# A change to a kernel

A Trainium2 kernel in Tile for eight cores. Each change is traced through the code before it is run; then its result is given, and at the end why.

## The inputs

From the reference program:

~~~python
D_MODEL = 1024
BATCH = 1
SEQ = 512
DEPTH = 1
HEAD_DIM = 64
N_HEADS_MOBA = 8
N_HEADS_DSA = 8
ROT_DIM = HEAD_DIM // 4
ROPE_THETA = 500000.0
MOBA_BLOCK = 256
MOBA_TOPK = 3
MOBA_Q_CHUNK = 16
IDX_HEADS = 8
IDX_DIM = 64
DSA_TOPK_MAX = 256
DSA_Q_CHUNK = 64
N_GROUPS = 4
EXPERTS_PER_GROUP = 8
N_EXPERTS = N_GROUPS * EXPERTS_PER_GROUP
EXPERT_TOPK = 2
D_EXPERT = 512
MOE_ROWS = 256
PLE_DIM = 256
RMS_EPS = 1e-6
A_W = N_HEADS_MOBA * HEAD_DIM
B_W = N_HEADS_DSA * HEAD_DIM
IQ_W = IDX_HEADS * IDX_DIM
IN_SPLITS = (A_W, A_W, A_W, B_W, B_W, B_W, IQ_W, IDX_DIM, IDX_HEADS, D_MODEL, D_MODEL)
IN_COLS = sum(IN_SPLITS)
kernel_name = "hybrid_moba_dsa_hiermoe_ple"
_drawn_inputs = setup_float32
def setup_float32(seed: int = 0) -> dict:
    key = jax.random.key(0)
    ks = jax.random.split(key, 20)
    f32 = jnp.float32
    nrm = lambda k, shape, fan_in: jax.random.normal(k, shape, f32) * (fan_in ** -0.5)
    gain = lambda k: 1.0 + 0.05 * jax.random.normal(k, (DEPTH, D_MODEL), f32)
    return {
        "x": jax.random.normal(ks[0], (BATCH, SEQ, D_MODEL), f32),
        "p": jax.random.normal(ks[1], (DEPTH, BATCH, SEQ, PLE_DIM), f32),
        "g_attn": gain(ks[2]),
        "w_in": nrm(ks[3], (DEPTH, D_MODEL, IN_COLS), D_MODEL),
        "w_br_a": nrm(ks[4], (DEPTH, A_W, D_MODEL), A_W),
        "w_br_b": nrm(ks[5], (DEPTH, B_W, D_MODEL), B_W),
        "w_out": nrm(ks[6], (DEPTH, D_MODEL, D_MODEL), D_MODEL),
        "g_ffn": gain(ks[7]),
        "w_grp": nrm(ks[8], (DEPTH, D_MODEL, N_GROUPS), D_MODEL),
        "b_grp": 0.01 * jax.random.normal(ks[9], (DEPTH, N_GROUPS), f32),
        "w_rt": nrm(ks[10], (DEPTH, D_MODEL, N_EXPERTS), D_MODEL),
        "b_rt": 0.01 * jax.random.normal(ks[11], (DEPTH, N_EXPERTS), f32),
        "w_gate": nrm(ks[12], (DEPTH, N_EXPERTS, D_MODEL, D_EXPERT), D_MODEL),
        "w_up": nrm(ks[13], (DEPTH, N_EXPERTS, D_MODEL, D_EXPERT), D_MODEL),
        "w_down": nrm(ks[14], (DEPTH, N_EXPERTS, D_EXPERT, D_MODEL), D_EXPERT),
        "g_ple": gain(ks[15]),
        "w_ple_gate": nrm(ks[16], (DEPTH, D_MODEL, D_MODEL), D_MODEL),
        "w_ple_proj": nrm(ks[17], (DEPTH, PLE_DIM, D_MODEL), PLE_DIM),
        "g_final": 1.0 + 0.05 * jax.random.normal(ks[18], (D_MODEL,), f32),
    }
def setup_float32(seed=0):
    import zlib
    import numpy as np
    out = dict(_drawn_inputs(seed))
    spreads = {}
    factors = {'b_grp': 11.523, 'b_rt': 4.321, 'g_ple': 6.316}
    for name, (base, spread) in spreads.items():
        noise = np.random.default_rng([zlib.crc32(name.encode()), seed]).standard_normal(out[name].shape)
        drawn = base * np.exp(spread * noise) if base else spread * noise
        out[name] = __import__('jax').numpy.asarray(drawn.astype(out[name].dtype))
    for name, factor in factors.items():
        out[name] = (out[name] * factor).astype(out[name].dtype)
    return out
def setup_inputs():
    return {k: jnp.asarray(v).astype(jnp.bfloat16) for k, v in setup_float32(0).items()}
~~~

## The kernel

This version passes the check below. Parts that the changes do not touch are left out, as marked.

~~~python
from contextlib import ExitStack
import numpy as np
import ml_dtypes
import concourse.bass as bass
from concourse import mybir
F32 = mybir.dt.float32
BF = mybir.dt.bfloat16
U32 = mybir.dt.uint32
I32 = mybir.dt.int32
ALU = mybir.AluOpType
ACT = mybir.ActivationFunctionType
AX = mybir.AxisListType
ENG = mybir.EngineType
GROUPS = [list(range(8))]
ALL = ("core_a", "core_b", "hbm")
NEG = -1.0e30
FLOOR = -1.0e29
EPS = 1e-6
CAP = 64
def input_shard_spec():
    return {
        "w_gate": (None, ALL, None, None),
        "w_up": (None, ALL, None, None),
        "w_down": (None, ALL, None, None),
    }
def _constants():
    p = np.arange(128)
    ident = np.eye(128)
# ... lines 29 to 51 left out
    ones = np.zeros((128, 128))
# ... lines 53 to 59 left out
    pair = (p[:, None] % 64 == p[None, :] % 64).astype(np.float64)
# ... lines 61 to 66 left out
    def pack(d, dt):
        off, o, arrs = {}, 0, []
        for k, v in d.items():
            off[k] = (o, v.shape[1])
            o += v.shape[1]
            arrs.append(np.asarray(v, dtype=np.float32))
        return np.concatenate(arrs, axis=1).astype(dt), off
    rot = np.concatenate([cos, sin], axis=1)[[*range(16), *range(64, 80)]].astype(ml_dtypes.bfloat16)
    return rot, pack(aparts, ml_dtypes.bfloat16), pack(parts, ml_dtypes.bfloat16), pack(fparts, np.float32)
def kernel(tc, ins, outs):
# ... lines 77 to 82 left out
    V, S, G, T = nc.vector, nc.scalar, nc.gpsimd, nc.tensor
    x_d = ins["x"][0]
    w_in = ins["w_in"][0]
    with tc.sbuf_pool(name="wts", bufs=1) as wp, \
            tc.sbuf_pool(name="rot", bufs=2) as rp, ExitStack() as phase, \
            tc.psum_pool(name="psx", bufs=1) as pxp, tc.psum_pool(name="ps", bufs=7) as pp:
        sb = phase.enter_context(tc.sbuf_pool(name="early", bufs=1))
        def ps(dt=F32, w=512, name="ps"):
            return pp.tile([128, w], dt, name=name, tag="ps")
        gate_on = [None]
        def load(out, in_):
            d = nc.sync.dma_start(out=out, in_=in_)
            if gate_on[0] is not None:
                tc.add_manual_dep(d.ins, gate_on[0].ins.name,
                                  mybir.DependencyInfo(mybir.DependencyClass.Sync, mybir.DependencyReason.DATA),
                                  reason="exchange first")
            return d
        def exchange(dst, src, stay=False, **pat):
            with tc.collective(replica_groups=GROUPS, shared_outs=[dst], sems=1) as cc:
                inc = cc.remote_dma_broadcast_einops(dst, src, remote_sem=cc.sems[0], **pat)
                cc.wait_inc(cc.sems[0], inc, acquire=[dst])
                trig = cc.last_trigger
            if not stay:
                gate_on[0] = trig
        def kp(ap):
            return ap.rearrange("(k p) f -> p k f", p=128)
        def warm(n, src=None):
            wps = ps(F32, 512, "warm")
            src = wsrc[:] if src is None else src
            for _ in range(n):
                T.matmul(wps[:], wsrc[:, 0:128], src, start=True, stop=True)
        spid = nc.sync.partition_id()
        vpid = nc.vector.partition_id()
        ca = wp.tile([128, ca_np.shape[1]], BF, name="ca")
        load(ca[:], ca_dram[:, :])
        grow1 = sb.tile([1, 1024], BF, name="grow1")
        load(grow1[:], ins["g_attn"][0:1, :])
        xt = [sb.tile([128, 1024], BF, name=f"xt{j}") for j in range(4)]
        for j in range(4):
            load(xt[j][:], x_d[j * 128:(j + 1) * 128, :])
        wikw = sb.tile([128, 8, 72], BF, name="wikw")
        load(wikw[:], kp(w_in[:, 3584:3656]))
        rot = wp.tile([128, 2, 512], BF, name="rot")
# ... lines 126 to 129 left out
        wiq = sb.tile([128, 8, 512], BF, name="wiq")
        load(wiq[:], kp(w_in[:, 3072:3584]))
        cf = wp.tile([128, cf_np.shape[1]], F32, name="cf")
        load(cf[:], cf_dram[:, :])
        grow = wp.tile([16, 128], BF, name="grow")
        load(grow[0:8, :], ins["g_ffn"][0].rearrange("(k p) -> k p", p=128))
        load(grow[8:16, :], ins["g_ple"][0].rearrange("(k p) -> k p", p=128))
        cb = wp.tile([128, cb_np.shape[1]], BF, name="cb")
        def C(n):
            if n in ("cos", "sin"):
                return rot[:, ("cos", "sin").index(n), :]
            if n in ca_off:
                o, w = ca_off[n]
                return ca[:, o:o + w]
            o, w = cb_off[n]
            return cb[:, o:o + w]
        def CF(n):
            o, w = cf_off[n]
            return cf[:, o:o + w]
        wq = sb.tile([128, 8, 6, 64], BF, name="wq")
# ... lines 150 to 152 left out
        wga = sb.tile([128, 8, 2, 128], BF, name="wga")
        for i in range(2):
            load(wga[:, :, i, :], kp(w_in[:, bass.ds(spid * 128 + 3656 + i * 1024, 128)]))
        xo = wp.tile([128, 512], BF, name="xo")
        for dh in range(2):
            load(xo[dh * 64:dh * 64 + 64, :], x_d[bass.ds(spid * 64, 64), dh * 512:dh * 512 + 512])
        po = sb.tile([64, 256], BF, name="po")
        load(po[:], ins["p"][0, 0][bass.ds(spid * 64, 64), :])
        wrt = wp.tile([128, 8, 40], BF, name="wrt")
# ... lines 162 to 164 left out
        brt = wp.tile([128, 40], BF, name="brt")
# ... lines 166 to 168 left out
        gfin = wp.tile([128, 512], BF, name="gfin")
        for dh in range(2):
            load(gfin[dh * 64:dh * 64 + 64, :],
                 ins["g_final"][dh * 512:dh * 512 + 512].unsqueeze(0).to_broadcast([64, 512]))
        gfr = wp.tile([128, 512], BF, name="gfr")
        for dh in range(2):
            load(gfr[dh * 64:dh * 64 + 64, :],
                 ins["g_ffn"][0:1, dh * 512:dh * 512 + 512].to_broadcast([64, 512]))
        wbr = sb.tile([128, 8, 1024], BF, name="wbr")
        load(wbr[0:64], ins["w_br_a"][0].rearrange("(r p) f -> p r f", p=64))
        load(wbr[64:128], ins["w_br_b"][0].rearrange("(r p) f -> p r f", p=64))
        wg, wu, wd = [None] * 4, [None] * 4, [None] * 4
        for e in range(3):
            wg[e] = wp.tile([128, 8, 512], BF, name=f"wg{e}")
            wu[e] = wp.tile([128, 8, 512], BF, name=f"wu{e}")
            wd[e] = wp.tile([128, 4, 1024], BF, name=f"wd{e}")
        def load_g(e, h=(0, 1)):
            for i in h:
                load(wg[e][:, 4 * i:4 * i + 4], kp(ins["w_gate"][0, e])[:, 4 * i:4 * i + 4])
        def load_u(e, h=(0, 1)):
            for i in h:
                load(wu[e][:, 4 * i:4 * i + 4], kp(ins["w_up"][0, e])[:, 4 * i:4 * i + 4])
        def load_d(e, h=(0, 1)):
            for i in h:
                load(wd[e][:, 2 * i:2 * i + 2], kp(ins["w_down"][0, e])[:, 2 * i:2 * i + 2])
        ident = C("ident")
        half_neg = wp.tile([128, 8], F32, name="half_neg")
        wsrc = wp.tile([128, 512], BF, name="wsrc")
        V.memset(wsrc[:], 0.0)
        V.memset(half_neg[:], -0.5)
        onec = wp.tile([128, 1], BF, name="onec")
        V.memset(onec[:], 1.0)
        c128 = wp.tile([128, 1], F32, name="c128")
        V.memset(c128[:], 128.0)
        onesf = sb.tile([128, 128], F32, name="onesf")
        V.memset(onesf[:], 1.0)
        def rstd_of(ssq, n, name):
            ms = rp.tile([128, n], F32, name=name + "ms", tag="rms_ms")
            V.tensor_scalar(ms[:], ssq, 1.0 / 1024.0, EPS, ALU.mult, ALU.add)
            r = rp.tile([128, n], F32, name=name + "r", tag="rms_r")
            G.tensor_tensor(r[:], ms[:], half_neg[:, 0:n], ALU.pow)
            return r
        manual = tc.manual_schedule(engines={ENG.DVE, ENG.Activation, ENG.Pool, ENG.PE})
        manual.__enter__()
        hT = sb.tile([128, 8, 512], BF, name="hT")
        ssq4 = sb.tile([128, 4], F32, name="ssq4")
        def square(j):
            sq = rp.tile([128, 1024], BF, name="sq", bufs=1)
            S.activation(sq[:], xt[j][:], ACT.Square, accum_out=ssq4[:, j:j + 1])
        onesb = sb.tile([1, 128], BF, name="onesb")
        V.memset(onesb[:], 1.0)
        gbc = sb.tile([128, 1024], BF, name="gbc")
# ... lines 221 to 229 left out
        xga = sb.tile([128, 8, 1024], BF, name="xga", tag="wout")
        xgs, tps = [None] * 4, [None] * 4
        def scale_x(j):
            xgs[j] = xga[:, j, :]
            V.tensor_tensor(xgs[j], xt[j][:], gbc[:], ALU.mult)
            tps[j] = ps(BF, 1024, f"xtp{j}")
            for k in range(8):
                T.transpose(tps[j][:, k * 128:(k + 1) * 128], xgs[j][:, k * 128:(k + 1) * 128], ident)
        def evac_x(j):
            t3 = tps[j][:].rearrange("p (k t) -> p k t", k=8)
            S.activation(hT[:, 0:4, j * 128:(j + 1) * 128], t3[:, 0:4], ACT.Copy)
            V.tensor_copy(hT[:, 4:8, j * 128:(j + 1) * 128], t3[:, 4:8])
# ... lines 242 to 254 left out
        hTo = sb.tile([128, 8, 64], BF, name="hTo")
        V.tensor_copy(hTo[:], hT[:, :, bass.ds(vpid * 64, 64)])
        wout = sb.tile([128, 8, 1024], BF, name="wout", tag="wout")
# ... lines 258 to 261 left out
        wik = sb.tile([128, 8, 2, 64], BF, name="wik")
# ... lines 263 to 273 left out
        cso = sb.tile([128, 2, 64], BF, name="cso")
        V.tensor_copy(cso[:, 0, :], C("cos")[:, bass.ds(vpid * 64, 64)])
        V.tensor_copy(cso[:, 1, :], C("sin")[:, bass.ds(vpid * 64, 64)])
        ms = sb.tile([128, 4], F32, name="ms")
        rc = sb.tile([128, 4], F32, name="rc")
        V.tensor_scalar(ms[:], ssq4[:], 1.0 / 1024.0, EPS, ALU.mult, ALU.add)
        G.tensor_tensor(rc[:], ms[:], half_neg[:, 0:4], ALU.pow)
        dg = sb.tile([128, 4, 128], F32, name="dg")
        for j in range(4):
            G.tensor_scalar(dg[:, j, :], CF("identf"), rc[:, j:j + 1], None, ALU.mult)
        pid64 = sb.tile([128, 1], F32, name="pid64")
        V.tensor_copy(pid64[:], CF("pidtab")[:, bass.ds(vpid, 1)])
        cm = sb.tile([128, 256], F32, name="cm")
        V.tensor_scalar(cm[:], CF("keyidx"), pid64[:, 0:1], NEG, ALU.is_gt, ALU.mult)
        iw = sb.tile([128, 8], F32, name="iw")
        V.tensor_copy(iw[:], iwp[:, 0:8])
        iwa = sb.tile([128, 8], F32, name="iwa")
        V.scalar_tensor_tensor(iwa[:], iw[:], -1.0, iw[:], ALU.mult, ALU.max)
        sgn = sb.tile([128, 8], F32, name="sgn")
        V.tensor_scalar(sgn[:], iw[:], 0.0, 2.0, ALU.is_ge, ALU.mult)
        V.tensor_scalar(sgn[:], sgn[:], -1.0, None, ALU.add)
        dsg = sb.tile([128, 8, 128], BF, name="dsg", tag="gbc")
        for h in range(8):
            V.tensor_scalar(dsg[:, h, :], ident, sgn[:, h:h + 1], None, ALU.mult)
        rlt = [sb.tile([128, 2, 2, 256], BF, name=f"rlt{i}", tag=f"xt{2 * i + 1}") for i in range(2)]
        ikT = sb.tile([128, 512], BF, name="ikT")
        kzb = rp.tile([128, 512], BF, name="kzb", tag="rope_zb")
# ... lines 301 to 303 left out
        kt1 = rp.tile([128, 512], BF, name="kt1", tag="rope_t1")
        kt2 = rp.tile([128, 512], BF, name="kt2", tag="rope_t2")
# ... lines 306 to 313 left out
        qzb = rp.tile([128, 256], BF, name="qzb", bufs=1)
# ... lines 315 to 321 left out
        iqT = sb.tile([128, 256], BF, name="iqT")
        qt1 = rp.tile([128, 256], BF, name="qt1", bufs=1)
        qt2 = rp.tile([128, 256], BF, name="qt2", bufs=1)
        def a4(ap):
            return ap.rearrange("p (a b) -> p a b", a=4)
# ... lines 327 to 344 left out
        rrks = sb.tile([128, 256], F32, name="rrks")
# ... lines 346 to 352 left out
        score = sb.tile([128, 256], F32, name="score")
        V.tensor_tensor(score[:], scp[:, 0:256], rrks[:], ALU.mult)
        V.tensor_tensor(score[:], score[:], cm[:], ALU.add)
        work = sb.tile([128, 256], F32, name="work")
        lst = sb.tile([128, 128], F32, name="lst")
        def rounds(lo, hi):
            for i in range(lo, hi):
                src = score if i == 0 else work
                V.max(lst[:, i * 8:i * 8 + 8], src[:])
                if i < 15:
                    V.match_replace(work[:], lst[:, i * 8:i * 8 + 8], src[:], -2.0e30)
# ... lines 364 to 367 left out
        rrow = sb.tile([128, 512], F32, name="rrow")
        S.activation(rrow[:], rowp[:], ACT.Copy)
        csr = sb.tile([128, 2, 512], BF, name="csr")
        G.tensor_tensor(csr[:, 0, :], C("cos"), rrow[:], ALU.mult)
        G.tensor_tensor(csr[:, 1, :], C("sin"), rrow[:], ALU.mult)
        qkT = sb.tile([128, 2, 512], BF, name="qkT", tag="xt2")
        qT, kT = qkT[:, 0], qkT[:, 1]
        def proj_rope(c, dst, zscale):
# ... lines 376 to 379 left out
            zb = rp.tile([128, 512], BF, name="zb", tag="rope_zb")
# ... lines 381 to 383 left out
            rb = rp.tile([128, 512], BF, name="rb")
            S.activation(rb[:], rps[:], ACT.Copy)
            t1 = rp.tile([128, 512], BF, name="t1", tag="rope_t1")
            t2 = rp.tile([128, 512], BF, name="t2", tag="rope_t2")
# ... lines 388 to 390 left out
        def rope_sum(r):
            t1, t2, dst = r
            sp_ = ps(F32, 512, "rsum")
            T.matmul(sp_[:], ident, t1[:], start=True, stop=False)
            T.matmul(sp_[:], ident, t2[:], start=False, stop=True)
            S.activation(dst, sp_[:], ACT.Copy)
        rk = proj_rope(1, kT, 1.0)
        rq = proj_rope(0, qT, 0.125)
        vt = sb.tile([128, 4, 128], BF, name="vt")
# ... lines 400 to 408 left out
        oT = sb.tile([128, 8, 64], BF, name="oT")
        oTf = oT[:].rearrange("p a b -> p (a b)")
        PT = sb.tile([128, 2, 4, 512], BF, name="PT", tag="wiq")
        def scores(b, j):
            r0 = b * 64
            w = (j + 1) * 128
            sp_ = ps(F32, 512, "S")
            T.matmul(sp_[:, 0:w], qT[r0:r0 + 64, j * 128:(j + 1) * 128], kT[r0:r0 + 64, 0:w],
                     start=True, stop=False, skip_group_check=True)
            if b == 0:
                T.matmul(sp_[:, w - 128:w], ident, C("tri"), start=False, stop=True, skip_group_check=True)
            return sp_
        def probs(b, j, sp_, nm):
            w = (j + 1) * 128
            P = rp.tile([128, 512], BF, name="P", bufs=4)
            sm = rp.tile([128, 1], F32, name="sm", bufs=4)
            S.activation(P[:, 0:w], sp_[:, 0:w], ACT.Exp, bias=nm[:, 0:1], accum_out=sm[:])
            return P, sm
        def outT(b, j):
            r0 = b * 64
            otp = ps(F32, 512, "otp")
            for kk in range(j + 1):
                T.matmul(otp[r0:r0 + 64, 0:128], vt[:, kk, r0:r0 + 64], PT[:, b, kk, j * 128:(j + 1) * 128],
                         start=(kk == 0), stop=(kk == j))
            S.activation(oTf[r0:r0 + 64, j * 128:(j + 1) * 128], otp[r0:r0 + 64, 0:128], ACT.Copy, scale=0.5)
        JS = (3, 2, 1, 0)
        sA = {j: scores(0, j) for j in JS}
        pA = {}
        for j in JS:
            w = (j + 1) * 128
            nm = rp.tile([128, 1], F32, name="nm", bufs=4)
            V.tensor_reduce(nm[:], sA[j][:, 0:w], AX.X, ALU.max, negate=True)
            pA[j] = probs(0, j, sA[j], nm)
        rounds(13, 16)
        oth = ps(F32, 512, "oth")
        T.matmul(oth[:, 0:128], CF("swap"), lst[:], start=True, stop=True)
        gat = sb.tile([128, 8, 2, 64], BF, name="gat", tag="xt0")
        gps_ = []
# ... lines 447 to 451 left out
        mins = sb.tile([128, 129], F32, name="mins")
# ... lines 453 to 455 left out
        thr = sb.tile([128, 1], F32, name="thr")
        V.tensor_reduce(thr[:], mins[:], AX.X, ALU.max)
        V.tensor_scalar(thr[:], thr[:], FLOOR, None, ALU.max)
        junk = sb.tile([128, 3, 128], F32, name="junk")
        cnt = sb.tile([128, 4], F32, name="cnt")
        V.tensor_scalar(junk[:, 0, :], lst[:], thr[:, 0:1], None, ALU.is_gt, ALU.add, accum_out=cnt[:, 0:1])
        V.tensor_scalar(junk[:, 1, :], oth[:, 0:128], thr[:, 0:1], None, ALU.is_gt, ALU.add, accum_out=cnt[:, 1:2])
        V.tensor_scalar(junk[:, 2, :], oth[:, 0:128], thr[:, 0:1], None, ALU.is_equal, ALU.add, accum_out=cnt[:, 2:3])
        eq = sb.tile([128, 256], F32, name="eq", tag="work")
        V.tensor_scalar(eq[:], score[:], thr[:, 0:1], -1.0, ALU.is_equal, ALU.mult)
        V.scalar_tensor_tensor(cnt[:, 3:4], cnt[:, 2:3], CF("half1"), cnt[:, 0:1], ALU.mult, ALU.add)
        cum = sb.tile([128, 256], F32, name="cum", tag="cm")
        V.tensor_tensor_scan(cum[:], eq[:], eq[:], 0.0, ALU.add, ALU.bypass)
        need = sb.tile([128, 1], F32, name="need")
        V.scalar_tensor_tensor(need[:], cnt[:, 3:4], cnt[:, 1:2], c128[:], ALU.add, ALU.subtract)
        V.scalar_tensor_tensor(cum[:], cum[:], need[:, 0:1], eq[:], ALU.is_ge, ALU.mult)
        nsel = sb.tile([128, 256], BF, name="nsel")
        V.scalar_tensor_tensor(nsel[:], score[:], thr[:, 0:1], cum[:], ALU.is_le, ALU.add)
        msk = sb.tile([128, 8, 256], BF, name="msk")
        exchange(msk[:], nsel[:], repeat="R p f -> S p R f")
        load_g(1, (1,))
        for j in JS:
            w = (j + 1) * 128
            P, sm = pA[j]
            rs = rp.tile([128, 1], F32, name="rs", bufs=4)
# ... lines 481 to 483 left out
            for kk in range(j + 1):
                T.transpose(tp[:, kk * 128:(kk + 1) * 128], P[:, kk * 128:(kk + 1) * 128], ident)
            S.activation(PT[:, 0, 0:j + 1, j * 128:(j + 1) * 128],
                         tp[:, 0:w].rearrange("p (k q) -> p k q", q=128), ACT.Copy)
        for j in JS:
            outT(0, j)
        for i in range(2):
            gth = rp.tile([128, 512], F32, name="gth")
            V.tensor_tensor(gth[:], gps_[i][:], rrow[:], ALU.mult)
            S.activation(gat[:, :, i, :], gth[:].rearrange("p (a b) -> p a b", b=64), ACT.Tanh, scale=0.5)
        gts = sb.tile([128, 8, 2, 64], BF, name="gts", tag="xt1")
        ppt = ps(BF, 1024, "ppt")
        for k in range(2):
            T.transpose(ppt[:, k * 64:k * 64 + 64], po[:, k * 128:(k + 1) * 128], ident[0:64, 0:64])
        poT = wp.tile([128, 2, 64], BF, name="poT")
        S.activation(poT[:], ppt[:, 0:128].rearrange("p (a b) -> p a b", a=2), ACT.Copy)
        gtp = ps(BF, 1024, "gtp")
        T.transpose(gtp[:, 0:16], grow[:], ident[0:16, 0:16])
        gcf = wp.tile([128, 2, 8], F32, name="gcf")
        S.activation(gcf[:], gtp[:, 0:16].rearrange("p (a b) -> p a b", a=2), ACT.Copy)
        wrg = wp.tile([128, 8, 40], F32, name="wrg")
        G.tensor_tensor(wrg[:], wrt[:], gcf[:, 0, :].unsqueeze(2).to_broadcast([128, 8, 40]), ALU.mult)
        sB = {j: scores(1, j) for j in JS}
        pB = {}
        for j in JS:
# ... lines 509 to 511 left out
            for half in range(2):
                for kh in range(2):
                    kw = min(256, w - kh * 256)
                    if kw > 0:
                        mm.append((half, kh, kw))
            for i, (half, kh, kw) in enumerate(mm):
                T.matmul(sp_[:, kh * 256:kh * 256 + kw], C(f"z{kh}{half}"), msk[:, 2 * j + half, 0:kw],
                         start=False, stop=(i == len(mm) - 1), skip_group_check=True)
            nm = rp.tile([128, 1], F32, name="nm", bufs=4)
            V.tensor_reduce(nm[:], sp_[:, 0:w], AX.X, ALU.max, negate=True)
            pB[j] = probs(1, j, sp_, nm)
        tps_ = {}
        for j in JS:
            w = (j + 1) * 128
            P, sm = pB[j]
            rs = rp.tile([128, 1], F32, name="rs", bufs=4)
# ... lines 528 to 530 left out
            for kk in range(j + 1):
                T.transpose(tp[:, kk * 128:(kk + 1) * 128], P[:, kk * 128:(kk + 1) * 128], ident)
            tps_[j] = tp
        for j in JS:
            w = (j + 1) * 128
            dst, src = PT[:, 1, 0:j + 1, j * 128:(j + 1) * 128], tps_[j][:, 0:w].rearrange("p (k q) -> p k q", q=128)
            if j % 2 == 0:
                V.tensor_copy(dst, src)
            else:
                S.activation(dst, src, ACT.Copy)
        for j in JS:
            outT(1, j)
        og = sb.tile([128, 8, 64], BF, name="og")
        gtsf, gatf = gts[:].rearrange("p r i f -> p r (i f)"), gat[:].rearrange("p r i f -> p r (i f)")
        with tc.collective(replica_groups=GROUPS, shared_outs=[gtsf, og[:]], sems=2) as cc:
            inc0 = cc.remote_dma_broadcast_einops(gtsf, gatf, remote_sem=cc.sems[0], rearrange="R p S f -> S p R f")
            t0 = cc.last_trigger
            inc1 = cc.remote_dma_broadcast_einops(og[:], oT[:], remote_sem=cc.sems[1], rearrange="R p S f -> S p R f")
            t1 = cc.last_trigger
            cc.wait_inc(cc.sems[0], inc0, acquire=[gtsf])
            cc.wait_inc(cc.sems[1], inc1, acquire=[og[:]])
        gate_on[0] = t0
        load_u(1, (0,))
# ... lines 554 to 559 left out
        mtab = sb.tile([128, 2, 512], BF, name="mtab", tag="xt3")
        mT = sb.tile([128, 8, 64], BF, name="mT")
        mTf = mT[:].rearrange("p a b -> p (a b)")
        for hf in range(2):
            for c in range(hf * 4, hf * 4 + 4):
                for r in range(8):
                    for i in range(2):
                        T.matmul(br[i][:, c * 64:c * 64 + 64], wbr[i * 64:i * 64 + 64, r, c * 128:(c + 1) * 128],
                                 og[i * 64:i * 64 + 64, r, :], start=(r == 0), stop=(r == 7))
            cs_ = slice(hf * 256, hf * 256 + 256)
            for i in range(2):
                V.scalar_tensor_tensor(mtab[:, i, cs_].rearrange("p (a b) -> p a b", b=64),
                                       gts[:, hf * 4:hf * 4 + 4, i, :], 1.0,
                                       br[i][:, cs_].rearrange("p (a b) -> p a b", b=64), ALU.add, ALU.mult)
            V.tensor_tensor(mTf[:, cs_], mtab[:, 0, cs_], mtab[:, 1, cs_], ALU.add)
        x1T = ps(F32, 512, "x1T")
        for k in range(8):
            dh = k // 4
            T.matmul(x1T[:, k * 64:k * 64 + 64], xo[:, (k % 4) * 128:(k % 4) * 128 + 128],
                     ident[:, dh * 64:dh * 64 + 64], start=(k == 0), stop=False, skip_group_check=True)
        xacc = pxp.tile([128, 512], F32, name="xacc")
        T.matmul(xacc[:], ident, xo[:], start=True, stop=False, skip_group_check=True)
        for ch in range(2):
            for c in range(ch * 4, ch * 4 + 4):
                for k in range(8):
                    T.matmul(x1T[:, k * 64:k * 64 + 64], wout[:, c, k * 128:(k + 1) * 128], mT[:, c, :],
                             start=False, stop=(c == 7), skip_group_check=True)
        for c in range(8):
            for dh in range(2):
                T.matmul(xacc[dh * 64:dh * 64 + 64, :], mT[:, c, :], wout[:, c, dh * 512:dh * 512 + 512],
                         start=False, stop=(c == 7), skip_group_check=True)
        phase.close()
        sb = phase.enter_context(tc.sbuf_pool(name="late", bufs=1, reuse_waits="tile"))
        wg[3] = sb.tile([128, 8, 512], BF, name="wg3")
        wu[3] = sb.tile([128, 8, 512], BF, name="wu3")
        wd[3] = sb.tile([128, 4, 1024], BF, name="wd3")
        wproj = sb.tile([128, 2, 1024], BF, name="wproj")
        wpg = sb.tile([128, 8, 1024], BF, name="wpg")
        def norm_own(src, name):
            sq = rp.tile([128, 512], BF, name=name + "sq", tag="nsq")
            s1 = rp.tile([128, 1], F32, name=name + "s1", tag="ns1")
            S.activation(sq[:], src, ACT.Square, accum_out=s1[:])
            sp2 = ps(F32, 512, name + "s2")
            T.matmul(sp2[:, 0:1], CF("pair"), s1[:], start=True, stop=True)
            return rstd_of(sp2[:, 0:1], 1, name)
        x1Tf = sb.tile([128, 8, 64], F32, name="x1Tf", tag="x1Tf")
        for hf in range(2):
            o_, i_ = x1Tf[:, hf * 4:hf * 4 + 4, :], x1T[:, hf * 256:hf * 256 + 256].rearrange("p (a b) -> p a b", b=64)
            if hf == 0:
                V.tensor_copy(o_, i_)
            else:
                S.activation(o_, i_, ACT.Copy)
        sqT = sb.tile([128, 512], BF, name="sqT", tag="sq3")
        S.activation(sqT[:], x1T[:], ACT.Square)
        lgp = ps(F32, 512, "lgp")
        for u in range(2):
# ... lines 616 to 622 left out
        x1g = sb.tile([128, 512], F32, name="x1g", tag="x1g")
        r2 = rstd_of(ssp[:, 0:1], 1, "n2")
        V.tensor_tensor(x1g[:], xacc[:], gfr[:], ALU.mult)
        xn2 = sb.tile([128, 512], BF, name="xn2", tag="xn2")
        S.activation(xn2[:], x1g[:], ACT.Copy, scale=r2[:, 0:1])
        hall = sb.tile([128, 8, 512], BF, name="hall", tag="hall")
        lg = sb.tile([128, 40], F32, name="lg")
        V.scalar_tensor_tensor(lg[:], lgp[:, 0:40], r2[:, 0:1], brt[:], ALU.mult, ALU.add)
        g8 = lg[:, 0:8]
        gm = sb.tile([128, 8], F32, name="gm")
        gi_ = sb.tile([128, 8], U32, name="gi_")
        V.max(gm[:], g8)
        V.max_index(gi_[:], gm[:], g8)
        ngm = sb.tile([128, 1], F32, name="ngm")
        V.tensor_scalar(ngm[:], gm[:, 0:1], -1.0, None, ALU.mult)
        eg = sb.tile([128, 4], F32, name="eg")
        es = sb.tile([128, 1], F32, name="es")
        S.activation(eg[:], lg[:, 0:4], ACT.Exp, bias=ngm[:, 0:1], accum_out=es[:])
        gif = sb.tile([128, 1], F32, name="gif")
        V.tensor_copy(gif[:], gi_[:, 0:1])
        ml = sb.tile([128, 32], F32, name="ml")
        V.tensor_scalar(ml[:], CF("grpid"), gif[:, 0:1], NEG, ALU.not_equal, ALU.mult)
        V.tensor_tensor(ml[:], ml[:], lg[:, 8:40], ALU.add)
        em = sb.tile([128, 8], F32, name="em")
        ei = sb.tile([128, 8], U32, name="ei")
        V.max(em[:], ml[:])
        V.max_index(ei[:], em[:], ml[:])
        eif = sb.tile([128, 2], F32, name="eif")
        V.tensor_copy(eif[:], ei[:, 0:2])
        dv = sb.tile([128, 1], F32, name="dv")
        V.tensor_tensor(dv[:], em[:, 1:2], em[:, 0:1], ALU.subtract)
        e2 = sb.tile([128, 1], F32, name="e2")
        S.activation(e2[:], dv[:], ACT.Exp)
        den = sb.tile([128, 1], F32, name="den")
        V.scalar_tensor_tensor(den[:], e2[:], 1.0, es[:], ALU.add, ALU.mult)
        w12 = sb.tile([128, 2], F32, name="w12")
        V.reciprocal(w12[:, 0:1], den[:])
        V.tensor_tensor(w12[:, 1:2], w12[:, 0:1], e2[:], ALU.mult)
        c1 = sb.tile([128, 32], F32, name="c1")
        V.tensor_scalar(c1[:], CF("iota32"), eif[:, 0:1], w12[:, 0:1], ALU.is_equal, ALU.mult)
        c2 = sb.tile([128, 32], F32, name="c2")
        V.tensor_scalar(c2[:], CF("iota32"), eif[:, 1:2], w12[:, 1:2], ALU.is_equal, ALU.mult)
        V.tensor_tensor(c1[:], c1[:], c2[:], ALU.add)
        cwa = sb.tile([128, 8, 32], F32, name="cwa")
        with tc.collective(replica_groups=GROUPS, shared_outs=[hall[:], cwa[:]], sems=2) as cc:
            inc0 = cc.remote_dma_broadcast_einops(hall[:], xn2[:], remote_sem=cc.sems[0], repeat="R p f -> S p R f")
            inc1 = cc.remote_dma_broadcast_einops(cwa[:], c1[:], remote_sem=cc.sems[1], repeat="R p f -> S p R f")
            gate_on[0] = cc.last_trigger
            cc.wait_inc(cc.sems[0], inc0, acquire=[hall[:]])
            cc.wait_inc(cc.sems[1], inc1, acquire=[cwa[:]])
        load_u(2)
        load_g(3)
        load_u(3)
        load_d(2)
        load_d(3)
        load(wproj[:], kp(ins["w_ple_proj"][0]))
        load(wpg[:], kp(ins["w_ple_gate"][0]))
        am = sb.tile([128, 8, 4], BF, name="am")
        V.tensor_scalar(am[:], cwa[:, :, bass.ds(vpid * 4, 4)], 0.0, None, ALU.is_gt)
        posp = ps(F32, 512, "posp")
        p3 = posp[:, 0:32].rearrange("p (r e) -> p r e", e=4)
        T.matmul(p3, C("trilt")[0:64, :], am[0:64], start=True, stop=False, skip_group_check=True)
        for r in range(7):
            T.matmul(p3[:, r + 1:8, :], C("ones")[0:64, :], am[0:64, r, :].unsqueeze(1).to_broadcast([64, 7 - r, 4]),
                     start=False, stop=(r == 6), skip_group_check=True)
        pm = sb.tile([128, 8, 4], BF, name="pm")
        V.scalar_tensor_tensor(pm[:], p3, 1.0, am[:], ALU.add, ALU.mult)
        cwl = sb.tile([128, 8, 4], BF, name="cwl")
        V.tensor_copy(cwl[:], cwa[:, :, bass.ds(vpid * 4, 4)])
        cntp = ps(F32, 512, "cntp")
        T.matmul(cntp[:, 0:32], C("ones")[0:64, :], am[0:64].rearrange("p r e -> p (r e)"), start=True, stop=True)
        ec = sb.tile([128, 4], F32, name="ec")
        em_ = sb.tile([128, 1], F32, name="em_")
        thr7 = sb.tile([128, 8], F32, name="thr7")
        nxf = sb.tile([128, 1], F32, name="nxf")
        nxi = sb.tile([128, 1], I32, name="nxi")
        pmf = sb.tile([128, 8, 4], F32, name="pmf")
        def count_passes():
            V.tensor_reduce(ec[:], cntp[:, 0:32].rearrange("p (r e) -> p e r", e=4), AX.X, ALU.add)
            V.tensor_reduce(em_[:], ec[:], AX.X, ALU.max)
            V.tensor_scalar(thr7[:], CF("pidtab"), float(CAP), em_[:, 0:1], ALU.add, ALU.is_lt, accum_out=None)
            V.tensor_reduce(nxf[:], thr7[:], AX.X, ALU.add)
            V.tensor_copy(nxi[:], nxf[:])
            V.scalar_tensor_tensor(pmf[:], p3, 1.0, am[:], ALU.add, ALU.mult)
        send = [sb.tile([128, 8, 256], BF, name=f"send{i}") for i in range(2)]
        recv = [sb.tile([128, 8, 256], BF, name=f"recv{i}") for i in range(2)]
        ppo = sb.tile([128, 512], F32, name="ppo", tag="x1g")
        def ple_proj():
            ppj = ps(F32, 512, "ppj")
            for k in range(2):
                for dh in range(2):
                    T.matmul(ppj[dh * 64:dh * 64 + 64, :], poT[:, k, :], wproj[:, k, dh * 512:dh * 512 + 512],
                             start=(k == 0), stop=(k == 1))
            S.activation(ppo[:], ppj[:], ACT.Copy, scale=0.5)
        def moe_pass(more=False):
            if more:
                V.tensor_scalar(pmf[:], pmf[:], -float(CAP), None, ALU.add)
                V.tensor_copy(pm[:], pmf[:])
            Sm = sb.tile([128, 8, 4, CAP], BF, name="Sm")
            for q in range(4):
                eng = V
                eng.tensor_tensor(Sm[:, 2 * q:2 * q + 2].rearrange("p r e s -> p (r e) s"),
                                  C("iota1").unsqueeze(1).to_broadcast([128, 8, CAP]),
                                  pm[:, 2 * q:2 * q + 2].rearrange("p r e -> p (r e)").unsqueeze(2).to_broadcast([128, 8, CAP]),
                                  ALU.is_equal)
            hs = sb.tile([128, 8, 256], BF, name="hs")
            gps = [ps(F32, 512, f"gps{i}") for i in range(4)]
            for r in range(8):
                for j in range(4):
                    for dh in range(2):
                        T.matmul(gps[dh * 2 + j // 2][:, (j % 2) * 256:(j % 2) * 256 + 256],
                                 hall[dh * 64:dh * 64 + 64, r, j * 128:(j + 1) * 128],
                                 Sm[dh * 64:dh * 64 + 64, r].rearrange("p e s -> p (e s)"),
                                 start=(r == 0 and j % 2 == 0), stop=(r == 7), skip_group_check=True)
            for b in range(4):
                dst = hs[:, 2 * b:2 * b + 2, :].rearrange("p a b -> p (a b)")
                if b % 2 == 0:
                    V.tensor_copy(dst, gps[b][:])
                else:
                    S.activation(dst, gps[b][:], ACT.Copy)
            ctp = ps(BF, 1024, "ctp")
            for pr in range(2):
                for r in range(8):
                    T.transpose(ctp[:, (pr * 8 + r) * 64:(pr * 8 + r) * 64 + 64],
                                Sm[0:64, r, 2 * pr:2 * pr + 2, :].rearrange("p e s -> p (e s)"), ident[0:64, 0:64])
            CT = sb.tile([128, 2, 8, 64], BF, name="CT")
            csp = ps(F32, 512, "csp")
# ... lines 750 to 753 left out
            cs = sb.tile([128, 2], F32, name="cs")
            hids = [sb.tile([128, 4, 64], BF, name=f"hid{e}") for e in range(4)]
            ys = [sb.tile([128, 2, 2, 256], BF, name=f"y{pr}") for pr in range(2)]
            def gate_up(e):
                gu = ps(F32, 512, "gu")
                for i, w_ in enumerate((wg, wu)):
                    for f in range(4):
                        o = i * 256 + f * 64
# ... lines 762 to 764 left out
                th = rp.tile([128, 256], F32, name="th")
                S.activation(th[:], gu[:, 0:256], ACT.Tanh, scale=0.5)
                V.scalar_tensor_tensor(th[:], th[:], 1.0, gu[:, 0:256], ALU.add, ALU.mult)
                V.scalar_tensor_tensor(hids[e][:].rearrange("p a b -> p (a b)"), th[:], 0.5, gu[:, 256:512],
                                       ALU.mult, ALU.mult)
            def down(pr, ch):
                yp = ps(F32, 512, "yp")
                for f in range(4):
                    for i in range(2):
                        T.matmul(yp[i * 64:i * 64 + 64, :], hids[2 * pr + i][:, f, :],
                                 wd[2 * pr + i][:, f, :].rearrange("p (d c) -> p d c", d=2)[:, :, ch * 256:ch * 256 + 256],
                                 start=(f == 0), stop=(f == 3))
                dst = ys[pr][:, ch].rearrange("p d c -> p (d c)")
                if pr == 0:
                    V.tensor_scalar(dst, yp[:], cs[:, pr:pr + 1], None, ALU.mult)
                else:
                    S.activation(dst, yp[:], ACT.Copy, scale=cs[:, pr:pr + 1])
            def scatter(ch):
                for s2 in range(4):
                    op = ps(F32, 512, "op")
                    for u in range(2):
                        for pr in range(2):
                            for dh in range(2):
                                T.matmul(op[dh * 64:dh * 64 + 64, u * 256:u * 256 + 256], CT[:, pr, 2 * s2 + u, :],
                                         ys[pr][:, ch, dh, :], start=(pr == 0), stop=(pr == 1))
                    o2 = op[:].rearrange("p (a b) -> p a b", a=2)
                    dst = send[ch][:, 2 * s2:2 * s2 + 2, :]
                    if more:
                        V.tensor_tensor(dst, o2, dst, ALU.add)
                    elif s2 % 2 == 0:
                        V.tensor_copy(dst, o2)
                    else:
                        S.activation(dst, o2, ACT.Copy)
            gate_up(0)
            S.activation(CT[:].rearrange("p a r t -> p (a r t)"), ctp[:], ACT.Copy)
            c3 = csp[:, 0:4].rearrange("p (a b) -> p a b", b=2)
            for i in range(2):
                V.tensor_copy(cs[i * 64:i * 64 + 64, :], c3[i * 64:i * 64 + 64, :, i])
            gate_up(1)
            gate_up(2)
            down(0, 0)
            gate_up(3)
            down(0, 1)
            down(1, 0)
            down(1, 1)
            if not more:
                ple_proj()
                count_passes()
            scatter(0)
            scatter(1)
        moe_pass()
        n_more = nc.values_load(nxi[0:1, 0:1], min_val=0, max_val=7)
        with tc.If(n_more > 0):
            with tc.For_i(0, n_more, 1):
                moe_pass(more=True)
        with tc.collective(replica_groups=GROUPS, shared_outs=[recv[0][:], recv[1][:]], sems=2) as cc:
            incs = [cc.remote_dma_broadcast_einops(recv[ch][:], send[ch][:], remote_sem=cc.sems[ch],
                                                   rearrange="R p S f -> S p R f") for ch in range(2)]
            for ch in range(2):
                cc.wait_inc(cc.sems[ch], incs[ch], acquire=[recv[ch][:]])
        x2b = sb.tile([128, 512], BF, name="x2b", tag="xn2")
        h3T = sb.tile([128, 8, 64], BF, name="h3T")
        gpp = ps(F32, 512, "gpp")
        s3 = sb.tile([128, 2], F32, name="s3")
        sq3 = sb.tile([128, 512], BF, name="sq3", tag="sq3")
        s3p = ps(F32, 512, "s3p")
        gple = gcf[:, 1, :].rearrange("p (d j) -> p d j", d=2)
        for ch in range(2):
            xs = xacc[:, ch * 256:ch * 256 + 256]
            for r in range(8):
                T.matmul(xs, ident, recv[ch][:, r, :], start=False, stop=(r == 7), skip_group_check=True)
            V.tensor_copy(x2b[:, ch * 256:ch * 256 + 256], xs)
            S.activation(sq3[:, ch * 256:ch * 256 + 256], xs, ACT.Square, accum_out=s3[:, ch:ch + 1])
            ptp_ = ps(BF, 1024, "pletp")
            for j in range(2):
                T.transpose(ptp_[:, j * 128:(j + 1) * 128], x2b[:, (2 * ch + j) * 128:(2 * ch + j + 1) * 128], ident)
            V.tensor_tensor(h3T[:].rearrange("p (d j) t -> p d j t", d=2)[:, :, 2 * ch:2 * ch + 2, :],
                            ptp_[:, 0:256].rearrange("p (j d t) -> p d j t", j=2, d=2),
                            gple[:, :, 2 * ch:2 * ch + 2].unsqueeze(3).to_broadcast([128, 2, 2, 64]), ALU.mult)
            T.matmul(s3p[:, 0:1], CF("pair"), s3[:, ch:ch + 1], start=(ch == 0), stop=(ch == 1))
            for n_, k in enumerate((2 * ch, 2 * ch + 1, 4 + 2 * ch, 5 + 2 * ch)):
                for dh in range(2):
                    T.matmul(gpp[dh * 64:dh * 64 + 64, :], h3T[:, k, :], wpg[:, k, dh * 512:dh * 512 + 512],
                             start=(ch == 0 and n_ == 0), stop=(ch == 1 and n_ == 3))
        r3 = rstd_of(s3p[:, 0:1], 1, "n3")
        r3h = sb.tile([128, 1], F32, name="r3h")
        V.tensor_scalar(r3h[:], r3[:], 0.5, None, ALU.mult)
        pth = sb.tile([128, 512], F32, name="pth", tag="x1Tf")
        x3 = sb.tile([128, 512], F32, name="x3")
        s4 = sb.tile([128, 2], F32, name="s4")
        s4p = ps(F32, 512, "s4p")
        for hf in range(2):
            cs_ = slice(hf * 256, hf * 256 + 256)
            S.activation(pth[:, cs_], gpp[:, cs_], ACT.Tanh, scale=r3h[:, 0:1])
        for hf in range(2):
            cs_ = slice(hf * 256, hf * 256 + 256)
            V.scalar_tensor_tensor(x3[:, cs_], pth[:, cs_], 1.0, ppo[:, cs_], ALU.add, ALU.mult)
            V.tensor_tensor(x3[:, cs_], x3[:, cs_], xacc[:, cs_], ALU.add)
            S.activation(sq3[:, cs_], x3[:, cs_], ACT.Square, accum_out=s4[:, hf:hf + 1])
            T.matmul(s4p[:, 0:1], CF("pair"), s4[:, hf:hf + 1], start=(hf == 0), stop=(hf == 1))
        r4 = rstd_of(s4p[:, 0:1], 1, "n4")
        x3g = sb.tile([128, 512], F32, name="x3g")
        V.tensor_tensor(x3g[:], x3[:], gfin[:], ALU.mult)
        fo = sb.tile([128, 512], BF, name="fo", tag="sq3")
        V.tensor_scalar(fo[:, 0:256], x3g[:, 0:256], r4[:, 0:1], None, ALU.mult)
        S.activation(fo[:, 256:512], x3g[:, 256:512], ACT.Copy, scale=r4[:, 0:1])
        fall = sb.tile([128, 8, 512], BF, name="fall", tag="hall")
        exchange(fall[:], fo[:], stay=True, repeat="R p f -> S p R f")
        o_d = outs[0][0].rearrange("(r t) (d f) -> d t r f", t=64, d=2)
        for dh in range(2):
            (nc.sync if dh == 0 else nc.scalar).dma_start(out=o_d[dh], in_=fall[dh * 64:dh * 64 + 64])
        manual.__exit__(None, None, None)
~~~

## The check

Each version is built for the chip and then run in the instruction-level simulator with its race detector on. The run must end, and the outputs must be finite and agree with the reference within bounds. A version can fail by a data race, a semaphore race, a deadlock, NaN or inf, wrong values, a read of memory that it has not written, or a refusal by the build. The simulator fills memory that was never written with NaN and refuses most reads of bytes that still belong to an earlier tile. Tile gives a tile its slot at its first write; tiles of one tag take their slots in the order in which the code first writes them, while other ready work may be reordered; a deadlock over slots is found when the kernel is built.

## Change 1, to the kernel above

~~~diff
--- before.py
+++ after.py
@@ -689,16 +689,18 @@
         V.scalar_tensor_tensor(pm[:], p3, 1.0, am[:], ALU.add, ALU.mult)
         cwl = sb.tile([128, 8, 4], BF, name="cwl")
         V.tensor_copy(cwl[:], cwa[:, :, bass.ds(vpid * 4, 4)])
-        cntp = ps(F32, 512, "cntp")
-        T.matmul(cntp[:, 0:32], C("ones")[0:64, :], am[0:64].rearrange("p r e -> p (r e)"), start=True, stop=True)
-        ec = sb.tile([128, 4], F32, name="ec")
+        ama = sb.tile([64, 8, 32], BF, name="ama")
+        V.tensor_scalar(ama[:], cwa[0:64], 0.0, None, ALU.is_gt)
+        ec = sb.tile([128, 32], F32, name="ec")
         em_ = sb.tile([128, 1], F32, name="em_")
         thr7 = sb.tile([128, 8], F32, name="thr7")
         nxf = sb.tile([128, 1], F32, name="nxf")
         nxi = sb.tile([128, 1], I32, name="nxi")
         pmf = sb.tile([128, 8, 4], F32, name="pmf")
         def count_passes():
-            V.tensor_reduce(ec[:], cntp[:, 0:32].rearrange("p (r e) -> p e r", e=4), AX.X, ALU.add)
+            cntp = ps(F32, 512, "cntp")
+            T.matmul(cntp[:, 0:256], C("ones")[0:64, :], ama[:].rearrange("p r e -> p (r e)"), start=True, stop=True)
+            V.tensor_reduce(ec[:], cntp[:, 0:256].rearrange("p (r e) -> p e r", e=32), AX.X, ALU.add)
             V.tensor_reduce(em_[:], ec[:], AX.X, ALU.max)
             V.tensor_scalar(thr7[:], CF("pidtab"), float(CAP), em_[:, 0:1], ALU.add, ALU.is_lt, accum_out=None)
             V.tensor_reduce(nxf[:], thr7[:], AX.X, ALU.add)
@@ -813,64 +815,68 @@
             scatter(0)
             scatter(1)
         moe_pass()
-        n_more = nc.values_load(nxi[0:1, 0:1], min_val=0, max_val=7)
-        with tc.If(n_more > 0):
-            with tc.For_i(0, n_more, 1):
-                moe_pass(more=True)
-        with tc.collective(replica_groups=GROUPS, shared_outs=[recv[0][:], recv[1][:]], sems=2) as cc:
-            incs = [cc.remote_dma_broadcast_einops(recv[ch][:], send[ch][:], remote_sem=cc.sems[ch],
-                                                   rearrange="R p S f -> S p R f") for ch in range(2)]
-            for ch in range(2):
-                cc.wait_inc(cc.sems[ch], incs[ch], acquire=[recv[ch][:]])
         x2b = sb.tile([128, 512], BF, name="x2b", tag="xn2")
         h3T = sb.tile([128, 8, 64], BF, name="h3T")
-        gpp = ps(F32, 512, "gpp")
         s3 = sb.tile([128, 2], F32, name="s3")
         sq3 = sb.tile([128, 512], BF, name="sq3", tag="sq3")
-        s3p = ps(F32, 512, "s3p")
-        gple = gcf[:, 1, :].rearrange("p (d j) -> p d j", d=2)
-        for ch in range(2):
-            xs = xacc[:, ch * 256:ch * 256 + 256]
-            for r in range(8):
-                T.matmul(xs, ident, recv[ch][:, r, :], start=False, stop=(r == 7), skip_group_check=True)
-            V.tensor_copy(x2b[:, ch * 256:ch * 256 + 256], xs)
-            S.activation(sq3[:, ch * 256:ch * 256 + 256], xs, ACT.Square, accum_out=s3[:, ch:ch + 1])
-            ptp_ = ps(BF, 1024, "pletp")
-            for j in range(2):
-                T.transpose(ptp_[:, j * 128:(j + 1) * 128], x2b[:, (2 * ch + j) * 128:(2 * ch + j + 1) * 128], ident)
-            V.tensor_tensor(h3T[:].rearrange("p (d j) t -> p d j t", d=2)[:, :, 2 * ch:2 * ch + 2, :],
-                            ptp_[:, 0:256].rearrange("p (j d t) -> p d j t", j=2, d=2),
-                            gple[:, :, 2 * ch:2 * ch + 2].unsqueeze(3).to_broadcast([128, 2, 2, 64]), ALU.mult)
-            T.matmul(s3p[:, 0:1], CF("pair"), s3[:, ch:ch + 1], start=(ch == 0), stop=(ch == 1))
-            for n_, k in enumerate((2 * ch, 2 * ch + 1, 4 + 2 * ch, 5 + 2 * ch)):
-                for dh in range(2):
-                    T.matmul(gpp[dh * 64:dh * 64 + 64, :], h3T[:, k, :], wpg[:, k, dh * 512:dh * 512 + 512],
-                             start=(ch == 0 and n_ == 0), stop=(ch == 1 and n_ == 3))
-        r3 = rstd_of(s3p[:, 0:1], 1, "n3")
         r3h = sb.tile([128, 1], F32, name="r3h")
-        V.tensor_scalar(r3h[:], r3[:], 0.5, None, ALU.mult)
         pth = sb.tile([128, 512], F32, name="pth", tag="x1Tf")
         x3 = sb.tile([128, 512], F32, name="x3")
         s4 = sb.tile([128, 2], F32, name="s4")
-        s4p = ps(F32, 512, "s4p")
-        for hf in range(2):
-            cs_ = slice(hf * 256, hf * 256 + 256)
-            S.activation(pth[:, cs_], gpp[:, cs_], ACT.Tanh, scale=r3h[:, 0:1])
-        for hf in range(2):
-            cs_ = slice(hf * 256, hf * 256 + 256)
-            V.scalar_tensor_tensor(x3[:, cs_], pth[:, cs_], 1.0, ppo[:, cs_], ALU.add, ALU.mult)
-            V.tensor_tensor(x3[:, cs_], x3[:, cs_], xacc[:, cs_], ALU.add)
-            S.activation(sq3[:, cs_], x3[:, cs_], ACT.Square, accum_out=s4[:, hf:hf + 1])
-            T.matmul(s4p[:, 0:1], CF("pair"), s4[:, hf:hf + 1], start=(hf == 0), stop=(hf == 1))
-        r4 = rstd_of(s4p[:, 0:1], 1, "n4")
         x3g = sb.tile([128, 512], F32, name="x3g")
-        V.tensor_tensor(x3g[:], x3[:], gfin[:], ALU.mult)
-        fo = sb.tile([128, 512], BF, name="fo", tag="sq3")
-        V.tensor_scalar(fo[:, 0:256], x3g[:, 0:256], r4[:, 0:1], None, ALU.mult)
-        S.activation(fo[:, 256:512], x3g[:, 256:512], ACT.Copy, scale=r4[:, 0:1])
-        fall = sb.tile([128, 8, 512], BF, name="fall", tag="hall")
-        exchange(fall[:], fo[:], stay=True, repeat="R p f -> S p R f")
-        o_d = outs[0][0].rearrange("(r t) (d f) -> d t r f", t=64, d=2)
-        for dh in range(2):
-            (nc.sync if dh == 0 else nc.scalar).dma_start(out=o_d[dh], in_=fall[dh * 64:dh * 64 + 64])
+        fo = sb.tile([128, 512], BF, name="fo", tag="sqf")
+        fall = wg[0]
+        def finish():
+            with tc.collective(replica_groups=GROUPS, shared_outs=[recv[0][:], recv[1][:]], sems=2) as cc:
+                incs = [cc.remote_dma_broadcast_einops(recv[ch][:], send[ch][:], remote_sem=cc.sems[ch],
+                                                       rearrange="R p S f -> S p R f") for ch in range(2)]
+                for ch in range(2):
+                    cc.wait_inc(cc.sems[ch], incs[ch], acquire=[recv[ch][:]])
+            gpp = ps(F32, 512, "gpp")
+            s3p = ps(F32, 512, "s3p")
+            gple = gcf[:, 1, :].rearrange("p (d j) -> p d j", d=2)
+            for ch in range(2):
+                xs = xacc[:, ch * 256:ch * 256 + 256]
+                for r in range(8):
+                    T.matmul(xs, ident, recv[ch][:, r, :], start=False, stop=(r == 7), skip_group_check=True)
+                V.tensor_copy(x2b[:, ch * 256:ch * 256 + 256], xs)
+                S.activation(sq3[:, ch * 256:ch * 256 + 256], xs, ACT.Square, accum_out=s3[:, ch:ch + 1])
+                ptp_ = ps(BF, 1024, "pletp")
+                for j in range(2):
+                    T.transpose(ptp_[:, j * 128:(j + 1) * 128], x2b[:, (2 * ch + j) * 128:(2 * ch + j + 1) * 128], ident)
+                V.tensor_tensor(h3T[:].rearrange("p (d j) t -> p d j t", d=2)[:, :, 2 * ch:2 * ch + 2, :],
+                                ptp_[:, 0:256].rearrange("p (j d t) -> p d j t", j=2, d=2),
+                                gple[:, :, 2 * ch:2 * ch + 2].unsqueeze(3).to_broadcast([128, 2, 2, 64]), ALU.mult)
+                T.matmul(s3p[:, 0:1], CF("pair"), s3[:, ch:ch + 1], start=(ch == 0), stop=(ch == 1))
+                for n_, k in enumerate((2 * ch, 2 * ch + 1, 4 + 2 * ch, 5 + 2 * ch)):
+                    for dh in range(2):
+                        T.matmul(gpp[dh * 64:dh * 64 + 64, :], h3T[:, k, :], wpg[:, k, dh * 512:dh * 512 + 512],
+                                 start=(ch == 0 and n_ == 0), stop=(ch == 1 and n_ == 3))
+            r3 = rstd_of(s3p[:, 0:1], 1, "n3")
+            V.tensor_scalar(r3h[:], r3[:], 0.5, None, ALU.mult)
+            s4p = ps(F32, 512, "s4p")
+            for hf in range(2):
+                cs_ = slice(hf * 256, hf * 256 + 256)
+                S.activation(pth[:, cs_], gpp[:, cs_], ACT.Tanh, scale=r3h[:, 0:1])
+            for hf in range(2):
+                cs_ = slice(hf * 256, hf * 256 + 256)
+                V.scalar_tensor_tensor(x3[:, cs_], pth[:, cs_], 1.0, ppo[:, cs_], ALU.add, ALU.mult)
+                V.tensor_tensor(x3[:, cs_], x3[:, cs_], xacc[:, cs_], ALU.add)
+                S.activation(sq3[:, cs_], x3[:, cs_], ACT.Square, accum_out=s4[:, hf:hf + 1])
+                T.matmul(s4p[:, 0:1], CF("pair"), s4[:, hf:hf + 1], start=(hf == 0), stop=(hf == 1))
+            r4 = rstd_of(s4p[:, 0:1], 1, "n4")
+            V.tensor_tensor(x3g[:], x3[:], gfin[:], ALU.mult)
+            V.tensor_scalar(fo[:, 0:256], x3g[:, 0:256], r4[:, 0:1], None, ALU.mult)
+            S.activation(fo[:, 256:512], x3g[:, 256:512], ACT.Copy, scale=r4[:, 0:1])
+            exchange(fall[:], fo[:], stay=True, repeat="R p f -> S p R f")
+            o_d = outs[0][0].rearrange("(r t) (d f) -> d t r f", t=64, d=2)
+            for dh in range(2):
+                (nc.sync if dh == 0 else nc.scalar).dma_start(out=o_d[dh], in_=fall[dh * 64:dh * 64 + 64])
+        n_more = nc.values_load(nxi[0:1, 0:1], min_val=0, max_val=7)
+        with tc.If(n_more > 0, preferred_fallthrough_block=False) as cmp:
+            with tc.For_i(0, n_more, 1):
+                moe_pass(more=True)
+            finish()
+        with cmp.Else():
+            finish()
         manual.__exit__(None, None, None)
~~~

### Trace

1. Hunks in diff order.
 - Count: `cntp` moves into `count_passes` and widens to `cntp[:, 0:256]`. New `ama` is [64, 8, 32] BF, and `ec` grows from 4 to 32 F32 columns.
 - Tail: `x2b`, `h3T`, `s3`, `sq3`, `r3h`, `pth`, `x3`, `s4`, `x3g` are declared before the branch.
 - `fo` changes tag from "sq3" to a new tag "sqf". `fall` becomes `wg[0]` instead of a tile of tag "hall".
 - The return exchange, PLE tail, final exchange and output DMA become `finish()`, traced once in the `If` after the loop and once in `Else`.

2. Count operands. `V.tensor_scalar(ama[:], cwa[0:64], 0.0, None, ALU.is_gt)` has 64 partitions and 256 elements on both sides. `cwa` arrives through `cc.wait_inc(cc.sems[1], inc1, acquire=[cwa[:]])`. The matmul contracts 64 partitions of `C("ones")[0:64, :]` with a [64, 256] moving operand and writes 256 F32 columns, which is 1024 bytes of one 2 KiB bank. The reduce view `"p (r e) -> p e r", e=32` gives [128, 32, 8], reduced over r into `ec` [128, 32]. Shapes and placement are legal.

3. Does the count stay right, and is it uniform? Before, `em_` was the largest count of one core's four experts; now it is the largest of all 32. `cwa` is built from all eight broadcasts, so every core holds the same table. With largest count 100, `64 < 100` is true and `128 < 100` is false, if `pidtab` is 64*r as `pid64` suggests; `n_more` is then 1 on every core. Extra passes on a core with smaller counts match no slot in `Sm` and add zeros. Collectives in the two branches are therefore entered alike on all cores.

4. PSUM order. `count_passes()` is called after `ple_proj()` and before `scatter(0)`. The new `cntp` takes one of seven "ps" slots and is read at once by the reduce. Removing the early `cntp` shortens a long life. No cycle over slots appears here.

5. Is `wg[0]` still being read when a peer writes `fall`? A peer sends `fo` only after receiving all `recv` blocks. This core sends `send` only after the scatter, which needs `ys`, hence `hids`, hence the gate matmuls with `wg`. In the `If` branch the loop passes come before `finish()` too. The chain `gate_up` -> `down` -> `scatter` -> `send` -> peer `recv` -> `fo` orders the reads before the remote write. Shape [128, 8, 512] BF fits.

6. Slots of branch tiles. `sq3` follows `sqT`, `x2b` follows `xn2`, `pth` follows `x1Tf`; each predecessor has its last use before the branch. `sq3` and `fo` are now both used in both branches; on one tag, `fo` in the `If` would wait for `sq3`, whose last use is in `Else`. The new tag "sqf" avoids that. Likewise `fall` no longer waits for `hall`, read by the loop pass. The price is space.

7. Does `xacc` accumulate twice? The two traces of `finish()` are in exclusive branches, so one executes. `start=False` adds onto the earlier group with bits set, as before.

8. Space: new per-partition bytes are `fo` 1024, `ama` 512 (64 partitions still reserve on all), and `ec` 128 in place of a padded 32. That is +1632, and `fall` gives none back, since tag "hall" keeps its 8192. The Trainium skill puts usable SBUF at about 208 KiB, 212992 bytes. The total must be formed.

9. Pool "wts", with 32-byte padding:
 - `rot` 2048, `grow` 256, `xo` 1024, `wrt` 640, `brt` 96, `gfin` 1024, `gfr` 1024: 6112.
 - Nine expert weights of 8192: 73728.
 - `half_neg`, `onec`, `c128` 96; `wsrc` 1024; `poT` 256; `gcf` 64; `wrg` 1280: 2720.
 - Sum 82560.
 - Constants whose widths are fixed by use. In F32: identf, pair, swap (128 each), keyidx 256, iota32 and grpid 32 each, pidtab 8, half1 1: 713 columns, 2852 bytes. In BF: ident, tri, trilt, ones (128 each), iota1 64, four z matrices 512: 1088 columns, 2176 bytes. At least 5028; `_constants` is partly left out, so more may exist.
 - Lower bound 87588.

10. Pool "rot": `sq` 2048; rope_zb, rope_t1, rope_t2 2048 each; `qzb`, `qt1`, `qt2` 1536; `rb` 2048; `P` 4 x 1024 = 4096; `gth` 4096; nsq 2048; `th` 2048. That is 24064. Small tags: rms_ms 64, rms_r 64, ns1 64, `sm` 128, `nm` 128, `rs` 128, 576. Sum 24640. With "wts": 112228.

11. Pool "late" before the change:
 - `wg3`, `wu3`, `wd3` 24576; `wproj` 4096; `wpg` 16384: 45056.
 - x1Tf 2048, sq3 1024, x1g 2048, xn2 1024, hall 8192: 14336.
 - `cwa` 1024; `send` and `recv` 16384: 17408.
 - `Sm` 4096, `hs` 4096, `CT` 2048, four `hid` 2048, two `y` 4096: 16384.
 - `h3T` 1024, `x3` 2048, `x3g` 2048: 5120.
 - Subtotal 98304. Small tiles: `lg` 160, `ml`, `c1`, `c2`, `pmf` 512, `am`, `pm`, `cwl` 192, and 22 of 32 bytes 704: 1568.
 - Sum 99872. Total 212100, which fits with 892 bytes to spare.

12. Cross-check with the "early" pool, at the same place in the stack. Its printed tiles (`wbr` 16384, wout 16384, `hT`, wiq and four xt at 8192 each group, `wq` 6144, and the rest) come to about 100300, total about 212500. That also lies just under 212992, which agrees with the tag reuse in that code and supports the limit.

13. After the change: 99872 + 1632 = 101504 for "late", and 112228 + 101504 = 213732. That exceeds 212992 by 740 bytes, counting only constants whose widths are visible. Declaring tiles ahead of the branch changes no size. Nothing in the diff removes an SBUF tag: "sq3" stays at 1024 for `sqT` and `sq3`, and "hall" stays for `hall`.

14. Weighing. The count, the branch uniformity, the `wg[0]` reuse and slot order hold. The fault met first is space in pool "late": three additions against a spare of under 900 bytes. The uncertainty is the exact allocator limit and the pool sum being over all tags. The forecast is a refusal at build for lack of SBUF space.

Verdict before the run: the build refuses it (chance of passing: 36 in 100).

### Result

The version passed the check.

## Why change 1 passed

A near version deadlocked:

~~~text
concourse.bass_interp.DeadlockException: Deadlock detected!
Tile fall_1763 (needed by I-2389, InstRemoteDMABroadcastHostgenTriggerAnt from kernel.py::101) is waiting for a slot of tag 'hall' of pool 'late' (bufs=1); all of that tag's slots are held by hall_1136.
If the tiles on a line above must be live at the same time, raise bufs= for their tag or give some of them another tag.
Core 0, ins I-2390, InstRegisterAlu from kernel.py::101 deadlocked waiting for instruction I-2389, InstRemoteDMABroadcastHostgenTriggerAnt from kernel.py::101 to start in instruction I-2390
[cut]
~~~

From that version to this one:

~~~diff
--- before.py
+++ after.py
@@ -826,5 +826,5 @@
         x3g = sb.tile([128, 512], F32, name="x3g")
         fo = sb.tile([128, 512], BF, name="fo", tag="sqf")
-        fall = sb.tile([128, 8, 512], BF, name="fall", tag="hall")
+        fall = wg[0]
         def finish():
             with tc.collective(replica_groups=GROUPS, shared_outs=[recv[0][:], recv[1][:]], sems=2) as cc:
~~~

The riskiest place is the buffer that receives the final broadcast inside an arm. In the near version, `fall` had tag "hall", with one slot. `hall` is read by `moe_pass(more=True)` inside the `If`, and `exchange(fall[:], ...)` is first issued in that same arm, after the loop.

The message decides the rule: `fall_1763` waits for a slot of tag 'hall', and "all of that tag's slots are held by hall_1136". Likely the release of `hall`, which depends on a reader in the loop under the `If`, could not be placed ahead of the write in that arm. The message names the slot and its holder, not that reader. Before the change, `fall` also had tag "hall", but its first write stood after the `If` had closed, which protected it.

`fall = wg[0]` asks for no slot. Its overwrite is safe by the code's own chain: a peer broadcasts `fo` only after receiving this core's `send`, which follows `scatter`, hence `down`, hence the `gate_up` of every pass. `wait_inc` with `acquire=[fall[:]]` then holds the output reads. The other tiles of pool "late" first written in the arms take tags whose earlier printed users ended before the branch, or, as with "sqf", a tag of their own.

On a chip. No chip run of this version is shown, and a pass in the simulator leaves that open.

The trace in hindsight. The space forecast of steps 10 to 14 went wrong. The additions in steps 9 to 11 and 13 are right as arithmetic, but step 10 counts 2112 bytes, nsq 2048 and ns1 64, for tiles that only `norm_own` makes, and no printed line calls `norm_own`. Without them step 11's total is 209988 and step 13's is 211620, which is 1372 below 212992. The limit, "about 208 KiB", was also taken as exact and used to refuse a total only 740 bytes above it.

Step 12 claimed to confirm that limit with "about 100300" and left "the rest" unsummed. The printed "early" tiles add to 100832 bytes per partition. With the 112228 of "wts" and "rot" that is 213060, already 68 above 212992 in the kernel stated to pass. That excess should have sent the trace back to its sums: without the 2112 bytes the total is 210948, which fits. The refusal had no support.

Step 6 had the decisive point, "`fall` no longer waits for `hall`, read by the loop pass", and step 5 closed the reuse of `wg[0]`. The last step outweighed both with the space sum.

To carry over. When a tail moves into the arms of an `If`, check each tile first written there for a one-slot tag whose holder is still read inside the `If`. Before forecasting a refusal for space from an approximate limit, add up the passing kernel by the same method and see whether it fits.
